# A change to a kernel

A Trainium2 kernel in Tile. Each change is traced through the code before it is run; then its result is given, and at the end why.

## The inputs

From the reference program:

~~~python
D_MODEL = 1024
BATCH = 1
SEQ = 512
DEPTH = 2
N_A_LAYERS = DEPTH // 2
N_B_LAYERS = DEPTH - N_A_LAYERS
MEM_LEN = 256
MEM_HEADS = 4
MEM_HEAD_DIM = 64
MEM_W = MEM_HEADS * MEM_HEAD_DIM
MIX_W = D_MODEL
MAIN_W = MIX_W - MEM_W
GLA_HEADS = 4
GLA_DV = MAIN_W // GLA_HEADS
GLA_DK = GLA_DV // 2
GLA_RANK = 16
GLA_GATE_NORM = 16.0
GLA_CHUNK = 16
NSA_HEADS = 12
NSA_GROUPS = 4
NSA_HEAD_DIM = MAIN_W // NSA_HEADS
NSA_REP = NSA_HEADS // NSA_GROUPS
CMP_BLOCK = 32
CMP_STRIDE = 16
CMP_HIDDEN = 128
SEL_BLOCK = 64
SEL_TOPK = 16
WINDOW = 512
Q_BLOCK = 64
REL_BUCKETS = 32
REL_MAX_DIST = 128
FFN_DIM = 2816
CONV_WIDTH = 3
EPS = 1e-6
GLA_SIZES = (GLA_HEADS * GLA_DK, GLA_HEADS * GLA_DK, GLA_HEADS * GLA_DV, GLA_HEADS * GLA_DV, GLA_RANK, MEM_W)
GLA_IN = sum(GLA_SIZES)
NSA_SIZES = (NSA_HEADS * NSA_HEAD_DIM, NSA_HEADS * 3, MEM_W)
NSA_IN = sum(NSA_SIZES)
SHARED_KV_W = 6 * NSA_GROUPS * NSA_HEAD_DIM
kernel_name = 'hybrid_gla_nsa_yoco_trunk'
~~~

The reference program's inputs, by name, type and shape:

~~~text
x: float32 [1, 512, 1024]
mem: float32 [1, 256, 1024]
norm_mix: float32 [2, 1024]
norm_mem: float32 [2, 1024]
w_mem_kv: float32 [2, 1024, 512]
w_out: float32 [2, 1024, 1024]
norm_ffn: float32 [2, 1024]
w_up: float32 [2, 1024, 5632]
conv_w: float32 [2, 3, 5632]
conv_b: float32 [2, 5632]
w_down: float32 [2, 2816, 1024]
gla_w_in: float32 [1, 1024, 2576]
gla_w_gate_up: float32 [1, 16, 384]
gla_b_gate: float32 [1, 384]
gla_out_norm: float32 [1, 192]
nsa_w_in: float32 [1, 1024, 1060]
kv_norm: float32 [1024]
w_kv_shared: float32 [1024, 1536]
cmp_pos: float32 [2, 32, 64]
cmp_w1: float32 [2, 2048, 128]
cmp_b1: float32 [2, 128]
cmp_w2: float32 [2, 128, 64]
cmp_b2: float32 [2, 64]
rel_bias: float32 [32, 12]
final_norm: float32 [1024]
~~~

## The kernel

This version passes the check below. Parts that the changes do not touch are left out, as marked.

~~~python
import math
from contextlib import ExitStack
import numpy as np
import concourse.bacc as bacc
import concourse.bass as bass
import concourse.tile as tile
from concourse import mybir
from concourse.bass_utils import run_bass_kernel_spmd
from concourse.masks import make_identity
F32 = mybir.dt.float32
FR = mybir.dt.float32r
AF = mybir.ActivationFunctionType
ALU = mybir.AluOpType
AX = mybir.AxisListType
S = 512
D = 1024
KC = 8
MEM = 256
FFN = 2816
NJ = FFN // 128
EPS = 1e-6
BIG = 1e30
GLA_H, DK, DV = 4, 96, 192
V_GAIN = 0
V_TAP = 64
V_CMPB1 = V_TAP + 2 * 44 * 4
V_POS = V_CMPB1 + 2
V_CMPB2 = V_POS + 32
V_GON = V_CMPB2 + 1
V_N = V_GON + 6
def _blocks(w, cols, width=128):
    a = w[:, cols]
    if a.shape[1] < width:
        a = np.concatenate([a, np.zeros((a.shape[0], width - a.shape[1]), a.dtype)], axis=1)
    return a.reshape(-1, 128, width).transpose(1, 0, 2).reshape(128, -1)
# ... lines 36 to 38 left out
    def add(name, a):
        index.setdefault(name, []).append(len(chunks))
        chunks.append(a)
    def moving(name, w, cols, rows):
        a = _blocks(w, cols, len(cols))
        a = a.reshape(128, 8, len(cols))
        for k in range(0, 8, rows):
            add(name, a[:, k:k + rows].reshape(128, -1))
# ... lines 47 to 86 left out
def pack_vectors(i):
# ... lines 88 to 97 left out
    cols.append(np.tile(i["gla_out_norm"][0], 4).reshape(6, 128).T)
# ... lines 99 to 114 left out
    def bucket(d):
        d = np.maximum(d, 0)
        large = 16 + (np.log(np.maximum(d, 1) / 16.0) / math.log(8.0) * 16).astype(np.int64)
        return np.where(d < 16, d, np.minimum(large, 31))
    def onehot(d):
        oh = np.zeros((33, d.size), np.float32)
        oh[np.where(d < 0, 32, bucket(d)), np.arange(d.size)] = 1.0
        return oh
# ... lines 123 to 126 left out
def host_inputs(i):
    wp, index = pack_weights(i)
    gw, nw = i["gla_w_in"][0], i["nsa_w_in"][0]
    arrays = {
# ... lines 131 to 135 left out
        "wgl": np.ascontiguousarray(_blocks(nw, np.arange(768, 804), 36)),
        "gup": np.concatenate([i["gla_w_gate_up"][0], i["gla_w_gate_up"][0], i["gla_b_gate"]]),
        "cw2": np.concatenate([i["cmp_w2"][0], i["cmp_w2"][0], i["cmp_w2"][1]], axis=1),
        "cb2": np.ascontiguousarray(i["cmp_b2"][1:2]),
        "rel": np.ascontiguousarray(i["rel_bias"]),
    }
    arrays.update(shape_constants())
    return arrays, index
class Trunk:
    def __init__(self, nc, tc, ctx, I, out, W):
        self.nc, self.tc, self.I, self.out, self.W = nc, tc, I, out, W
        P = lambda name, bufs, **kw: ctx.enter_context(tc.tile_pool(name=name, bufs=bufs, **kw))
        self.const = P("const", 1)
        self.keep = P("keep", 1)
        self.xp = P("xp", 8)
        self.wraw = P("wraw", 3)
        self.wsp = P("wsp", 3)
        self.tmp = P("tmp", 1)
        self.small = P("small", 4)
        self.psum = P("psum", 1, space=bass.MemoryType.PSUM)
        self.dram = P("dram", 1, space=bass.MemoryType.DRAM)
        self.n = 0
    def t(self, pool, shape, tag, dt=F32, bufs=None):
        self.n += 1
        kw = {} if bufs is None else {"bufs": bufs}
        name = f"{tag}_{self.n}"
        n = math.prod(shape[1:])
        if pool in (self.psum, self.dram, self.small) or n % 64 == 0:
            return pool.tile(shape, dt, tag=tag, name=name, **kw)
        flat = pool.tile([shape[0], (n + 63) // 64 * 64], dt, tag=tag, name=name, **kw)[:, :n]
        dims = "abcd"[:len(shape) - 1]
        return flat.rearrange(f"p ({' '.join(dims)}) -> p {' '.join(dims)}", **dict(zip(dims, shape[1:])))
    def ps(self, tag):
        return self.t(self.psum, [128, 512], tag, bufs={"acc": 2, "sc": 2, "pt": 2, "po": 2}[tag])
    def setup(self):
        nc, I = self.nc, self.I
        self.wlr = self.const.tile([128, 152], F32, tag="wlr", name="wlr")[:, 24:]
        nc.sync.dma_start(self.wlr, I["wlr"])
        self.vec = self.t(self.const, [128, V_N], "vec")
        nc.scalar.dma_start(self.vec, I["vec"])
        self.h = [self.t(self.keep, [128, S], f"h{k}") for k in range(KC)]
        for k in range(KC):
            (nc.scalar if k % 2 else nc.sync).dma_start(self.h[k], I["xT"][128 * k:128 * k + 128, :])
        self.ident = self.t(self.const, [128, 128], "ident")
        make_identity(nc, self.ident)
        self.ones = self.t(self.const, [128, 128], "ones")
        nc.vector.memset(self.ones, 1.0)
        idle = self.ps("pt")
        for _ in range(14):
            nc.tensor.matmul(idle[:, :128], self.ones, self.ones, start=True, stop=True)
        self.mhalf = self.t(self.const, [128, 8], "mhalf")
        nc.scalar.activation(self.mhalf, self.ones[:, :8], AF.Copy, scale=-0.5)
    def gain(self, n, k):
        return self.vec[:, V_GAIN + 8 * n + k:V_GAIN + 8 * n + k + 1]
    def wload(self, i):
        raw = self.t(self.wraw, [128, 1024], "wraw")
        self.nc.sync.dma_start(raw, self.I["wp"][i])
        return raw
    def wget(self, i, gain=None, ks=range(KC)):
        nc = self.nc
        raw = self.wload(i)
        if gain is not None:
            a, n = V_GAIN + 8 * gain + ks[0], len(ks)
            g = self.vec[:, a:a + n].unsqueeze(2).to_broadcast([128, n, 1024 // n])
            v = raw.rearrange("p (k c) -> p k c", k=n)
            nc.gpsimd.tensor_tensor(out=v, in0=v, in1=g, op=ALU.mult)
        wh = self.t(self.wsp, [128, 1024], "wh", FR)
        wl = self.t(self.wsp, [128, 1024], "wl", FR)
        nc.scalar.activation(wh, raw, AF.Copy)
        nc.vector.tensor_tensor(out=wl, in0=raw, in1=wh.bitcast(F32), op=ALU.subtract)
        return wh, wl
    def split(self, src, pool, shape, tag, scale=None):
        hi = self.t(pool, shape, tag + "h", FR)
        lo = self.t(pool, shape, tag + "l", FR)
        self.split_to(hi, lo, src, scale)
        return hi, lo
    def split_to(self, hi, lo, src, scale=None):
        nc = self.nc
        if scale is None:
            nc.scalar.activation(hi, src, AF.Copy)
            nc.vector.tensor_tensor(out=lo, in0=src, in1=hi.bitcast(F32), op=ALU.subtract)
        else:
            nc.scalar.activation(hi, src, AF.Copy, scale=scale)
            nc.vector.scalar_tensor_tensor(out=lo, in0=src, scalar=scale, in1=hi.bitcast(F32), op0=ALU.mult, op1=ALU.subtract)
    def split_x(self, gain, ks=range(KC)):
        for k in ks:
            self.x[k] = self.split(self.h[k], self.xp, [128, S], "x", scale=None if gain is None else self.gain(gain, k))
    def projA(self, ps, w, M=128, N=S, x=None, late=False, at=()):
        wh, wl = w
        x = x or self.x
        steps = [(k, u, i) for k in range(KC) for u, i in ((wh, 0), (wl, 0), (wh, 1))]
        if late:
            steps.sort(key=lambda t: t[1] is wl)
        at = dict(at)
        for n, (k, u, i) in enumerate(steps):
            if n in at:
                at[n]()
            self.nc.tensor.matmul(ps[:M, :N], u[:, M * k:M * k + M], x[k][i][:, :N], start=n == 0, stop=n == 23)
    def projB(self, *a, **kw):
        for _ in self.stepsB(*a, **kw):
            pass
    def stepsB(self, name, first, rows, N, banks, x, gain=None):
        nc = self.nc
        for c in range(KC // rows):
            ks = range(rows * c, rows * c + rows)
            wh, wl = self.wget(self.W[name][first + c], gain, ks)
            for r, k in enumerate(ks):
                xh, xl = x[k]
                a, b = wh[:, N * r:N * r + N], wl[:, N * r:N * r + N]
                for t, ps in enumerate(banks):
                    ts = slice(128 * t, 128 * t + 128)
                    for n, (s_, m_) in enumerate(((xh[:, ts], a), (xh[:, ts], b), (xl[:, ts], a))):
                        nc.tensor.matmul(ps[:, :N], s_, m_, start=k == 0 and n == 0, stop=k == KC - 1 and n == 2)
                    yield
    def sq_step(self, k, src, N, tag=""):
        nc = self.nc
        if k == 0:
            self.sqacc = self.t(self.tmp if not tag else self.mpool, [128, N], "sqacc" + tag, bufs=1)
            nc.scalar.activation(self.sqacc, src, AF.Square)
        else:
            sq = self.t(self.tmp if not tag else self.mpool, [128, N], "sq" + tag, bufs=2)
            nc.scalar.activation(sq, src, AF.Square)
            nc.vector.tensor_tensor(out=self.sqacc, in0=self.sqacc, in1=sq, op=ALU.add)
    def rms_sums(self, N, tag):
        nc, nt = self.nc, N // 128
        ps = self.ps("pt")
        for t in range(nt):
            nc.tensor.matmul(ps[:, t:t + 1], self.sqacc[:, 128 * t:128 * t + 128], self.ones[:, 0:1], start=True, stop=True)
        self.rc = self.t(self.small, [128, nt], "rc" + tag, bufs=2)
        nc.vector.tensor_scalar(self.rc, ps[:, :nt], 1.0 / D, EPS, op0=ALU.mult, op1=ALU.add)
        nc.gpsimd.tensor_tensor(out=self.rc, in0=self.rc, in1=self.mhalf[:, :nt], op=ALU.pow)
    def rms_rows(self, N, tag):
        pb = self.ps("pt")
        for t in range(N // 128):
            self.nc.tensor.transpose(pb[:, 128 * t:128 * t + 128], self.rc[:, t:t + 1].to_broadcast([128, 128]), self.ident)
        self.rb = self.t(self.tmp if not tag else self.mpool, [128, N], "rb" + tag, bufs=1)
        self.nc.scalar.copy(self.rb, pb[:, :N])
    def rms_at(self, first, second, N=S, tag=""):
        return {first: lambda: self.rms_sums(N, tag), second: lambda: self.rms_rows(N, tag)}
    def residual(self, m, ps, gain, split=True):
        nc = self.nc
        nc.vector.tensor_tensor(out=self.h[m], in0=ps, in1=self.h[m], op=ALU.add)
        self.sq_step(m, self.h[m], S)
        if split:
            self.split_x(gain, [m])
    def dup(self, dst, src, lo):
        for r in range(2):
            self.nc.sync.dma_start(dst[64 * r:64 * r + 64], src[lo:lo + 64])
    def stack_k(self, dst, kd):
        nc = self.nc
        nc.scalar.activation(dst, kd, AF.Copy)
        nc.vector.tensor_tensor(out=dst[64:], in0=kd[64:], in1=dst[64:].bitcast(F32), op=ALU.subtract)
    def stack_q(self, qf, pool, qpool, bufs=1):
        out = []
        for hh in range(2):
            qd = self.t(qpool, [128, S], "qd", bufs=2)
            self.dup(qd, qf, 64 * hh)
            out.append([self.t(pool, [128, S], f"Q{c}{hh}", FR, bufs=bufs) for c in "hl"])
            self.split_to(out[hh][0], out[hh][1], qd)
        return out
    def project_q(self, w, rb, pool, bufs=1):
        ps = self.ps("acc")
        self.projA(ps, w)
        qf = self.t(pool, [128, S], "qf", bufs=bufs)
        self.nc.vector.scalar_tensor_tensor(out=qf, in0=ps, scalar=-0.125, in1=rb, op0=ALU.mult, op1=ALU.mult)
        return qf
    def mem_kv(self, l, keep):
        nc, I = self.nc, self.I
        mK = []
        with self.tc.tile_pool(name=f"memp{l}", bufs=2, side="right") as pool:
            mx = []
            self.mpool = pool
            for k in range(KC):
                mt = self.t(pool, [128, MEM], "mt", bufs=3)
                nc.sync.dma_start(mt, I["memT"][128 * k:128 * k + 128, :])
                self.sq_step(k, mt, MEM, "m")
                mh = self.t(pool, [128, MEM], f"mh{k}", FR, bufs=1)
                ml = self.t(pool, [128, MEM], f"ml{k}", FR, bufs=1)
                self.split_to(mh, ml, mt, self.gain(2 + l, k))
                mx.append((mh, ml))
            pk = [self.ps("acc") for _ in range(2)]
            self.projA(pk[0], self.wget(self.W[f"memk{l}"][0]), N=MEM, x=mx, at={12: lambda: self.rms_sums(MEM, "m")})
            self.projA(pk[1], self.wget(self.W[f"memk{l}"][1]), N=MEM, x=mx, at={8: lambda: self.rms_rows(MEM, "m")})
            rc, rb = self.rc, self.rb
            for m in range(2):
                ps = pk[m]
                kf = self.t(pool, [128, MEM], "mkf", bufs=1)
                nc.vector.tensor_tensor(out=kf, in0=ps[:, :MEM], in1=rb, op=ALU.mult)
                for hh in range(2):
                    kd = self.t(pool, [128, MEM], "mkd")
                    self.dup(kd, kf, 64 * hh)
                    K = self.t(keep, [128, MEM], f"mK{2 * m + hh}", FR, bufs=1)
# ... lines 328 to 335 left out
    def mem_att(self, qfs, pool, mK, mV, mo, first, fill, qpool):
        nc = self.nc
        Q, P, PT = {}, {}, {}
# ... lines 339 to 354 left out
        def turn(m, qt):
            ts = slice(128 * qt, 128 * qt + 128)
            if qt == 0:
                PT[m] = [self.t(pool, [128, 2, S], f"mPT{hh}", bufs=1) for hh in range(2)]
            for hh in range(2):
                pt = self.ps("pt")
                for kt in range(2):
                    nc.tensor.transpose(pt[:, 128 * kt:128 * kt + 128], P[m, qt][:, hh, 128 * kt:128 * kt + 128], self.ident)
                eng = nc.vector.tensor_copy if hh else nc.scalar.copy
                eng(PT[m][hh][:, :, ts], pt[:, :256].rearrange("p (k t) -> p k t", k=2))
        def out(m):
            po = self.ps("pt")
            for kt in range(2):
                for hh in range(2):
                    g = 2 * m + hh
                    nc.tensor.matmul(po[64 * hh:64 * hh + 64, :], mV[:, kt, 64 * g:64 * g + 64], PT[m][hh][:, kt, :], start=kt == 0, stop=kt == 1)
            self.split_to(mo[m][0], mo[m][1], po)
        Q[0] = self.stack_q(qfs[0], pool, qpool)
        first()
        for m in range(2):
            for qt in range(4):
                scores(m, qt)
                if m and not qt:
                    out(0)
                if qt == 3 and not m:
                    Q[1] = self.stack_q(qfs[1], pool, qpool)
                if qt:
                    turn(m, qt - 1)
                fill()
            turn(m, 3)
            fill()
        out(1)
    def gla_layer(self):
        nc, I, tc = self.nc, self.I, self.tc
        with ExitStack() as outer:
            pool = outer.enter_context(tc.tile_pool(name="gla", bufs=1))
            mo = [tuple(self.t(pool, [128, S], f"mo{m}{c}", FR) for c in "hl") for m in range(2)]
            qk = self.t(pool, [DK, 4, 2, 4, 128], "qk")
            la2 = self.t(pool, [128, 4, 2, 384], "la2", FR)
            lev = self.t(pool, [128, 512], "lev", FR)
            v = self.t(pool, [128, 4, 768], "v")
            gnh = self.t(pool, [128, 6], "gnh")
            nc.vector.tensor_scalar_mul(gnh, self.vec[:, V_GON:V_GON + 6], 0.5)
            with tc.tile_pool(name="glap", bufs=1) as pp:
                wg = self.t(pp, [128, 8, 32], "wg", FR)
                wlr = self.wlr.rearrange("p (k c) -> p k c", k=8)
                self.split_to(wg[:, :, :16], wg[:, :, 16:], wlr)
                self.split_x(0)
                ps = self.ps("po")
                for k in range(KC):
                    for i in range(2):
                        nc.tensor.matmul(ps[:32], wg[:, k], self.x[k][i], start=k + i == 0, stop=k == KC - 1 and i == 1)
                early = [self.wget(self.W[name][j]) for j, name in ((0, "glak"), (0, "glaq"), (1, "glak"))]
                for k in range(KC):
                    self.sq_step(k, self.h[k], S)
                def queries_keys(i):
                    j, r = divmod(i, 2)
                    if i < 3:
                        qp = qps[i]
                    else:
                        qp = self.ps("sc" if i == 3 else "acc")
                        self.projA(qp, self.wget(self.W[("glak", "glaq")[r]][j]))
                    sc = DK ** -0.5 if r else 1.0
                    for lo, hi, dst in ((0, DK, qk[:, :, r, j, :]), (DK, 128, qk[32 * j:32 * j + 32, :, r, 3, :])):
                        nc.vector.scalar_tensor_tensor(out=dst, in0=qp[lo:hi].rearrange("p (c t) -> p c t", c=4), scalar=sc,
                                                       in1=rb[lo:hi].rearrange("p (c t) -> p c t", c=4), op0=ALU.mult, op1=ALU.mult)
                qps = [self.ps(tag) for tag in ("acc", "acc", "sc")]
                for i in range(3):
                    self.projA(qps[i], early[i], late=i == 0, at=self.rms_at(0, 12) if i == 2 else ())
                rc, rb = self.rc, self.rb
                for i in range(4):
                    queries_keys(i)
                gup = self.t(pp, [128, 384], "gup")
                nc.gpsimd.memset(gup, 0.0)
                nc.sync.dma_start(gup[:33], I["gup"])
                lev0 = self.t(pp, [128, 512], "lev0")
                nc.sync.dma_start(lev0, I["c_lev"])
                lr = self.t(pp, [128, S], "lr")
                nc.gpsimd.memset(lr, 1.0)
                nc.vector.tensor_tensor(out=lr[:32], in0=ps[:32], in1=rb[:32], op=ALU.mult)
                la = self.t(pp, [128, 4, 384], "la")
                lad = self.t(pp, [128, 4, 2, 384], "lad")
                pz = []
                for c in range(4):
                    z = self.ps("pt" if c >= 2 else "po")
                    nc.tensor.matmul(z[:, :384], lr[:, 128 * c:128 * c + 128], gup, start=True, stop=True)
                    nc.scalar.activation(la[:, c, :], z[:, :384], AF.Abs)
                    pz.append(z)
                nc.scalar.activation(la, la, AF.Exp, scale=-1.0)
                nc.scalar.activation(la, la, AF.Ln, bias=self.ones[:, 0:1])
                for c in range(4):
                    nc.vector.scalar_tensor_tensor(out=la[:, c, :], in0=pz[c][:, :384], scalar=0.0, in1=la[:, c, :],
                                                   op0=ALU.min, op1=ALU.subtract)
                for b in range(2):
                    for r in range(2):
                        nc.sync.dma_start(lad[64 * r:64 * r + 64, :, b, :], la[64 * b:64 * b + 64])
                nc.gpsimd.tensor_copy(lev, lev0)
                for i in (4, 5):
                    queries_keys(i)
                for c in range(4):
                    nc.scalar.activation(la2[:, c], lad[:, c], AF.Copy)
                    nc.vector.tensor_tensor(out=la2[64:, c], in0=lad[64:, c], in1=la2[64:, c].bitcast(F32), op=ALU.subtract)
            with tc.tile_pool(name="memk0", bufs=1, side="right") as mk:
                mK, mV = self.mem_kv(0, mk)
                with tc.tile_pool(name="mema0", bufs=1, side="right") as mp:
                    qfs = [self.project_q(self.wget(self.W["glamq"][m]), rb, mp, bufs=2) for m in range(2)]
                    def values():
                        for g, (rows, N) in enumerate(((2, 512), (4, 256))):
                            pv = [self.ps("acc" if t < 2 else "po") for t in range(4)]
                            yield from self.stepsB("glav", 4 * g, rows, N, pv, self.x)
                            for t in range(4):
                                nc.scalar.activation(v[:, t, 512 * g:512 * g + N], pv[t][:, :N], AF.Copy, scale=rc[:, t:t + 1])
                    vs = values()
                    upto = lambda n: lambda: [next(vs, None) for _ in range(n)]
                    self.mem_att(qfs, mp, mK, mV, mo, upto(8), upto(6), mp)
                    for _ in vs:
                        pass
            with tc.tile_pool(name="glac", bufs=2) as cp:
# ... lines 473 to 476 left out
                for C in Cs:
                    nc.gpsimd.memset(C[64:, :64], 0.0)
                sgT = [self.t(cp, [128, S], f"sg{f}", bufs=1) for f in range(6)]
                main = [None] * 6 + mo
                def gates():
                    for f in range(6):
                        wh, wl = self.wget(self.W["glag"][f])
                        ps = self.ps("acc")
                        for k in range(KC):
                            ws = slice(128 * k, 128 * k + 128)
                            xh, xl = self.x[k]
                            for i, (a, b) in enumerate(((wh, xh), (wl, xh), (wh, xl))):
                                nc.tensor.matmul(ps, a[:, ws], b, start=k + i == 0, stop=k == KC - 1 and i == 2)
                                if k < KC - 1 or i < 2:
# ... lines 491 to 497 left out
                def gated(n, fs):
                    for f in fs:
                        pt = self.ps("pt")
                        for i in range(2):
                            nc.tensor.transpose(pt[:, 128 * i:128 * i + 128], v[:, 2 * n + i, 128 * f:128 * f + 128], self.ident)
                        g = sgT[f][:, half(n)]
                        nc.vector.scalar_tensor_tensor(out=g, in0=pt[:, :256], scalar=gnh[:, f:f + 1], in1=g, op0=ALU.mult, op1=ALU.mult)
                def parts(n, fs):
                    for f in fs:
                        if main[f] is None:
                            main[f] = (self.t(self.xp, [128, S], "xh", FR), self.t(self.xp, [128, S], "xl", FR))
                        self.split_to(main[f][0][:, half(n)], main[f][1][:, half(n)], sgT[f][:, half(n)])
                def exps(c, E, h):
                    for b in range(2):
                        pe = self.ps("sc")
                        nc.tensor.matmul(pe[:DK], la2[:, c, b, DK * h:DK * h + DK], lev, start=True, stop=True)
                        nc.scalar.activation(E[:, :, h, 64 * b:64 * b + 64], pe[:DK].rearrange("p (a t) -> p a t", a=8), AF.Exp, scale=1.0 / 16.0)
# ... lines 515 to 536 left out
                def front(c, h, E, x1, tot):
                    pa = self.ps("pt")
# ... lines 539 to 546 left out
                    C = Cs[(4 * c + h) % 3]
# ... lines 548 to 574 left out
                def norm(c, p, ss, pos):
                    for i in range(2):
                        h = 2 * p + i
                        nc.scalar.activation(v[:, c, DV * h:DV * h + DV], pos[i][:, :DV], AF.Copy, scale=ss[:, i:i + 1])
                out_w, out_ps = {}, {}
                def first_parts(m):
                    out_w[m] = self.wget(self.W["out0"][m])
                    out_ps[m] = self.ps("acc" if m < 2 else "sc")
                    yield from self.out_part(out_ps[m], out_w[m], main, (6, 7), True)
                def work():
                    yield from gates()
                    gated(0, (5,))
                    for f in range(6):
                        parts(0, (f,))
                    for m in range(2):
                        yield from first_parts(m)
                    for m in range(2):
                        yield from self.out_part(out_ps[m], out_w[m], main, range(6), False, half(0))
# ... lines 593 to 595 left out
                def norms():
                    while late:
                        norm(*late.pop())
                def backs(c, p, fr, n, now):
                    ss = self.t(self.small, [128, 2], "oss")
                    pos = []
                    for i in range(2):
                        pos.append(back(c, 2 * p + i, *now, fr[i], ss))
                        fill(n)
                    nc.vector.tensor_scalar(ss, ss, 1.0 / DV, EPS, op0=ALU.mult, op1=ALU.add)
                    nc.gpsimd.tensor_tensor(out=ss, in0=ss, in1=self.mhalf[:, :2], op=ALU.pow)
                    late.append((c, p, ss, pos))
# ... lines 608 to 613 left out
                for c in range(4):
# ... lines 615 to 617 left out
                    if more:
                        new = decayed()
                        E = new[0]
# ... lines 621 to 648 left out
                for m in (2, 3):
                    for _ in first_parts(m):
                        pass
                    for _ in self.out_part(out_ps[m], out_w[m], main, range(6), False, half(0)):
                        pass
                norms()
                gated(1, (3, 4, 5))
                parts(1, (3, 4, 5))
                for m in range(4):
                    for _ in self.out_part(out_ps[m], out_w[m], main, range(6), False, half(1)):
                        pass
                    self.residual(m, out_ps[m], 4)
            self.w_out(0, main, first=4)
    def out_part(self, ps, w, main, ks, start, cols=slice(0, S)):
        stop = cols.stop == S and not start
        for k in ks:
            o = slice(128 * k, 128 * k + 128)
            for i, (a, b) in enumerate(((w[0], main[k][0]), (w[1], main[k][0]), (w[0], main[k][1]))):
                self.nc.tensor.matmul(ps[:, cols], a[:, o], b[:, cols], start=start and i == 0 and k == ks[0], stop=stop and k == 5 and i == 2)
                yield
    def w_out(self, l, main, first=0, lead=3):
        ws, banks = {}, {}
        def part(m, ks, start):
            for _ in self.out_part(banks[m], ws[m], main, ks, start):
                pass
        for m in range(first, 8):
            if m == first:
                for n in range(m, m + lead if not first else m + 1):
                    ws[n] = self.wget(self.W[f"out{l}"][n])
                    banks[n] = self.ps("acc" if n - first < 2 else "sc")
                    part(n, (6, 7), True)
            elif m not in ws:
                ws[m] = self.wget(self.W[f"out{l}"][m])
                banks[m] = self.ps("acc")
                part(m, (6, 7), True)
            part(m, range(6), False)
            self.residual(m, banks[m], 4 + l)
    def ffn(self, l, last):
        nc = self.nc
        with self.tc.tile_pool(name=f"ffn{l}", bufs=2) as pool:
            if last:
                self.hg = []
            ah = [self.t(pool, [128, S], f"ah{j}", FR, bufs=1) for j in range(NJ)]
            al = [self.t(pool, [128, S], f"al{j}", FR, bufs=1) for j in range(NJ)]
            for j in range(NJ):
                hc, pu = [], []
                for half in range(2):
                    pu.append(self.ps("acc"))
                    self.projA(pu[half], self.wget(self.W[f"up{l}"][2 * j + half]), at=self.rms_at(0, 12) if j == 0 and half else ())
                if not last and j == 0:
                    self.bias_rows(pool)
                rb = self.rb
                for half in range(2):
                    ps = pu[half]
                    col = V_TAP + 176 * l + 4 * (22 * half + j)
                    tap = lambda i: self.vec[:, col + i:col + i + 1]
                    u = self.t(pool, [128, S], "u")
                    nc.vector.tensor_tensor(out=u, in0=ps, in1=rb, op=ALU.mult)
                    c = self.t(pool, [128, S], f"hc{half}")
                    nc.scalar.activation(c, u, AF.Identity, scale=tap(2), bias=tap(3))
                    nc.vector.scalar_tensor_tensor(out=c[:, 1:], in0=u[:, :S - 1], scalar=tap(1), in1=c[:, 1:], op0=ALU.mult, op1=ALU.add)
                    nc.vector.scalar_tensor_tensor(out=c[:, 2:], in0=u[:, :S - 2], scalar=tap(0), in1=c[:, 2:], op0=ALU.mult, op1=ALU.add)
                    hc.append(c)
                nc.scalar.activation(hc[0], hc[0], AF.Silu)
                nc.vector.tensor_tensor(out=hc[0], in0=hc[0], in1=hc[1], op=ALU.mult)
                self.split_to(ah[j], al[j], hc[0])
            w = None
            for m in range(7 if last else 8):
                ps = self.ps("acc")
                n = 0
                for k in range(NJ):
                    b = m * NJ + k
                    if b % 8 == 0:
                        w = self.wget(self.W[f"down{l}"][b // 8])
                    o = slice(128 * (b % 8), 128 * (b % 8) + 128)
                    for a, x in ((w[0], ah[k]), (w[1], ah[k]), (w[0], al[k])):
                        nc.tensor.matmul(ps, a[:, o], x, start=n == 0, stop=n == 3 * NJ - 1)
                        n += 1
                if last:
                    nc.vector.tensor_tensor(out=self.h[m], in0=ps, in1=self.h[m], op=ALU.add)
                    self.sq_step(m, self.h[m], S)
                    self.hg.append(self.t(self.xp, [128, S], "xh"))
                    nc.scalar.activation(self.hg[m], self.h[m], AF.Copy, scale=self.gain(7, m))
                else:
                    self.residual(m, ps, None)
            if last:
                self.ends(ah, al, w)
    def ends(self, ah, al, w):
        nc = self.nc
        ws, b0 = {7 * NJ // 8: w}, 7 * NJ
        for c in range(b0 // 8 + 1, 22):
            ws[c] = self.wget(self.W["down1"][c])
        h = self.h[7]
        self.hg.append(self.t(self.xp, [128, S], "xh"))
        sq = self.t(self.tmp, [128, S], "sq", bufs=2)
        tile = lambda t: slice(128 * t, 128 * t + 128)
        sums = self.ps("pt")
        turned, rc, last = {}, {}, []
        banks = {(0, 0): "po", (1, 0): "po", (0, 1): "sc", (1, 1): "pt", (2, 0): "acc", (3, 0): "acc", (2, 1): "po", (3, 1): "po"}
        def turn(t, half):
            turned[t, half] = self.ps(banks[t, half])
            for k in range(4 * half, 4 * half + 4):
                ins = nc.tensor.transpose(turned[t, half][:, 128 * (k % 4):128 * (k % 4) + 128], self.hg[k][:, tile(t)], self.ident)
                if last and half:
                    self.tc.add_manual_dep(ins.ins, last[0].ins.name, mybir.DependencyInfo(mybir.DependencyClass.NoSync, mybir.DependencyReason.DATA), reason="order")
        def norm(c):
            for t in (2 * c, 2 * c + 1):
                nc.tensor.matmul(sums[:, t:t + 1], self.sqacc[:, tile(t)], self.ones[:, 0:1], start=True, stop=False)
                last[:] = [nc.tensor.matmul(sums[:, t:t + 1], sq[:, tile(t)], self.ones[:, 0:1], start=False, stop=True)]
            rc[c] = self.t(self.small, [128, 2], "rc", bufs=2)
            nc.vector.tensor_scalar(rc[c], sums[:, 2 * c:2 * c + 2], 1.0 / D, EPS, op0=ALU.mult, op1=ALU.add)
            nc.gpsimd.tensor_tensor(out=rc[c], in0=rc[c], in1=self.mhalf[:, :2], op=ALU.pow)
        def put(c):
            for t in (2 * c, 2 * c + 1):
                y = self.t(self.wraw, [128, D], "wraw") if t < 3 else self.t(self.wsp, [128, D], "wh")
                r = rc[c][:, t - 2 * c:t - 2 * c + 1]
                nc.scalar.activation(y[:, :512], turned[t, 0], AF.Copy, scale=r)
                nc.vector.tensor_scalar_mul(y[:, 512:], turned[t, 1], r)
                if t < 3:
                    nc.sync.dma_start(self.out[tile(t), :], y)
                else:
                    nc.scalar.dma_start(self.out[tile(t), :512], y[:, :512])
                    nc.sync.dma_start(self.out[tile(t), 512:], y[:, 512:])
        def half(c, at):
            cs = slice(256 * c, 256 * c + 256)
            ps = self.ps(("acc", "sc")[c])
            n = 0
            for k in range(NJ):
                if k in at:
                    at[k]()
                wh, wl = ws[(b0 + k) // 8]
                o = slice(128 * ((b0 + k) % 8), 128 * ((b0 + k) % 8) + 128)
                for a, x in ((wh, ah[k]), (wl, ah[k]), (wh, al[k])):
                    nc.tensor.matmul(ps[:, :256], a[:, o], x[:, cs], start=n == 0, stop=n == 3 * NJ - 1)
                    n += 1
            nc.vector.tensor_tensor(out=h[:, cs], in0=ps[:, :256], in1=h[:, cs], op=ALU.add)
            nc.scalar.activation(sq[:, cs], h[:, cs], AF.Square)
            nc.vector.tensor_scalar_mul(self.hg[7][:, cs], h[:, cs], self.gain(7, 7))
        half(0, {14: lambda: turn(0, 0), 18: lambda: turn(1, 0)})
        half(1, {5: lambda: norm(0), 6: lambda: turn(0, 1), 8: lambda: turn(1, 1), 10: lambda: put(0), 14: lambda: turn(2, 0), 18: lambda: turn(3, 0)})
        norm(1)
        turn(2, 1)
        turn(3, 1)
        put(1)
    def bias_rows(self, pool):
        nc, I = self.nc, self.I
        tb = self.t(pool, [33, 12], "tb", bufs=1)
        nc.vector.memset(tb, BIG)
        tb0 = self.t(pool, [32, 12], "tb0", bufs=1)
        nc.scalar.dma_start(tb0, I["rel"])
        nc.vector.tensor_scalar_mul(tb[:32], tb0, -1.0)
        ohr = self.t(pool, [33, 1024], "ohr", bufs=1)
        nc.scalar.dma_start(ohr, I["c_ohr"])
        self.vs = self.t(pool, [12, 1024], "vs", bufs=1)
        for a in range(2):
            ps = self.ps("pt")
            nc.tensor.matmul(ps[:12, :], tb, ohr[:, 512 * a:512 * a + 512], start=True, stop=True)
            nc.vector.tensor_copy(self.vs[:, 512 * a:512 * a + 512], ps[:12, :])
        self.vecd = self.t(self.dram, [12, 1024], "vecd")
        nc.scalar.dma_start(self.vecd, self.vs)
    def nsa_layer(self):
        nc, I, tc = self.nc, self.I, self.tc
        GKV, GMIX = 6, 1
        with ExitStack() as outer:
            pool = outer.enter_context(tc.tile_pool(name="nsa", bufs=1))
            mo = [tuple(self.t(pool, [128, S], f"mo{m}{c}", FR) for c in "hl") for m in range(2)]
            K = [self.t(pool, [128, 2, S], f"K{g}", FR) for g in range(4)]
            V = self.t(pool, [128, 4, 8, 64], "V")
            kcT = self.t(pool, [128, 4, 32], "kcT")
            vcz = [self.t(pool, [128, 2, 64], f"vcz{g}") for g in range(2)]
            for g in range(2):
                nc.gpsimd.memset(vcz[g], 0.0)
            gates = self.t(pool, [128, 4, 36], "gates")
            cmask = self.t(pool, [128, 32], "cmask")
            nc.scalar.dma_start(cmask, I["c_cmask"])
            with tc.tile_pool(name="nsap", bufs=2) as pp:
                T = [self.t(pp, [128, 4, S], f"T{j}", bufs=1) for j in range(2)]
                for j in range(2):
                    pk = []
                    for m in range(2):
                        pk.append(self.ps("acc"))
                        self.projA(pk[m], self.wget(self.W["kvc"][2 * j + m], GKV), at=self.rms_at(0, 12) if m and not j else ())
                    rc, rb = self.rc, self.rb
                    for m in range(2):
                        ps = pk[m]
                        kf = self.t(pp, [128, S], "kf")
                        nc.vector.tensor_tensor(out=kf, in0=ps, in1=rb, op=ALU.mult)
                        for hh in range(2):
                            g = 2 * m + hh
                            nc.sync.dma_start(T[j][0:64, g, :], kf[64 * hh:64 * hh + 64, :])
                            nc.sync.dma_start(T[j][64:128, g, 0:S - 1], kf[64 * hh:64 * hh + 64, 1:S])
                wgl = self.t(pp, [128, 288], "wgl", bufs=1)
                nc.sync.dma_start(wgl, I["wgl"])
                v_ = wgl.rearrange("p (k c) -> p k c", k=8)
                nc.gpsimd.tensor_tensor(out=v_, in0=v_, in1=self.vec[:, V_GAIN + 8 * GMIX:V_GAIN + 8 * GMIX + 8].unsqueeze(2).to_broadcast([128, 8, 36]),
                                        op=ALU.mult)
                w = self.t(pp, [128, 8, 100], "wglf", FR, bufs=1)
                nc.gpsimd.memset(w.bitcast(F32), 0.0)
                self.split_to(w[:, :, :36], w[:, :, 64:], v_)
                both = self.t(pp, [100, 36], "both", bufs=1)
                nc.gpsimd.memset(both, 0.0)
                for lo in (0, 64):
                    nc.gpsimd.tensor_copy(both[lo:lo + 36], self.ident[lo:lo + 36, lo:lo + 36])
                ps = self.ps("acc")
                for k in range(KC):
                    for i in range(2):
                        nc.tensor.matmul(ps[:100], w[:, k], self.x[k][i], start=k + i == 0, stop=k == KC - 1 and i == 1)
                gt = self.t(pp, [100, S], "gt", bufs=1)
                nc.vector.tensor_tensor(out=gt, in0=ps[:100], in1=rb[:100], op=ALU.mult)
                ps = self.ps("pt")
# ... lines 859 to 887 left out
                for j in range(2):
                    w1 = [self.wload(self.W[f"cmpw1{j}"][c]) for c in range(2)]
                    TP = []
# ... lines 891 to 914 left out
                    ps = self.ps("pt")
# ... lines 916 to 930 left out
            qp = outer.enter_context(tc.tile_pool(name="nsaq", bufs=1))
# ... lines 932 to 934 left out
            def pe(ins):
                if last:
                    tc.add_manual_dep(ins.ins, last[0].ins.name, mybir.DependencyInfo(mybir.DependencyClass.NoSync, mybir.DependencyReason.DATA),
                                      reason="order")
                last[:] = [ins]
# ... lines 940 to 969 left out
            def scores(s):
                a, qts = steps[s]
                for hh in range(2):
# ... lines 973 to 975 left out
                    for j, qt in enumerate(qts):
                        n = 128 * (qt + 1)
                        ts = slice(128 * qt, 128 * qt + 128)
                        P = Ps[a, qt, hh] = self.t(wp, [128, 2, n], f"P{qt}", bufs=2)
                        bias = bass.AP(tensor=st.tensor, offset=st.offset + 383 + n, ap=[st.ap[0], [-1, n]])
                        mn = self.t(self.small, [128, 2], "smn", bufs=6)
                        for brs in ((0, 1),) if qt < 2 else ((0,), (1,)):
# ... lines 983 to 989 left out
                            if qt == qts[1] and brs[-1]:
# ... lines 991 to 994 left out
                                for i, t in enumerate(qts):
                                    P = Ps[a, t, hh]
# ... lines 997 to 999 left out
            with ExitStack() as ms:
                mk = ms.enter_context(tc.tile_pool(name="memk1", bufs=1, side="right"))
                mK, mV = self.mem_kv(1, mk)
                wp = outer.enter_context(tc.tile_pool(name="nsaw", bufs=1))
                mp = ms.enter_context(tc.tile_pool(name="mema1", bufs=1, side="right"))
                qfs = [self.project_q(self.wget(self.W["nsamq"][m], GMIX), rb, mp, bufs=2) for m in range(2)]
                def values():
                    pv = [self.ps("acc" if t < 2 else "po") for t in range(4)]
                    yield from self.stepsB("nsav", 0, 2, 512, pv, self.x, GKV)
                    for t in range(4):
                        nc.scalar.activation(V[:, t], pv[t].rearrange("p (a d) -> p a d", d=64), AF.Copy, scale=rc[:, t:t + 1])
# ... lines 1011 to 1031 left out
            with tc.tile_pool(name="nsac", bufs=2) as cp:
# ... lines 1033 to 1065 left out
                    pt = self.ps("pt")
# ... lines 1067 to 1070 left out
                def weights_t(s):
                    a, qts = steps[s]
                    for hh in range(2):
                        for qt in qts:
                            n = 128 * (qt + 1)
                            P = Ps.pop((a, qt, hh))
                            PT = PTs[a, qt, hh] = self.t(cp, [128, 2, n], f"PT{qt}")
# ... lines 1078 to 1085 left out
                def values(s):
# ... lines 1087 to 1090 left out
                    for qt in qts:
                        ts = slice(128 * qt, 128 * qt + 128)
                        T = [PTs.pop((a, qt, hh)) for hh in range(2)]
# ... lines 1094 to 1139 left out
    def build(self):
        nc = self.nc
        self.x = [None] * KC
        self.setup()
        self.gla_layer()
        self.ffn(0, False)
        self.nsa_layer()
        self.ffn(1, True)
def build(arrays, index):
    nc = bacc.Bacc("TRN2", target_bir_lowering=False, num_devices=1)
    I = {n: nc.dram_tensor(f"in_{n}", a.shape, mybir.dt.from_np(a.dtype), kind="ExternalInput").ap() for n, a in arrays.items()}
    out = nc.dram_tensor("out", (S, D), F32, kind="ExternalOutput").ap()
    with tile.TileContext(nc) as tc, ExitStack() as ctx:
        Trunk(nc, tc, ctx, I, out, index).build()
    return nc
def kernel(**inputs):
    arrays, index = host_inputs({k: np.asarray(v) for k, v in inputs.items()})
    nc = build(arrays, index)
    r = run_bass_kernel_spmd(nc, [{f"in_{n}": a for n, a in arrays.items()}], core_ids=[0])
    return np.ascontiguousarray(r.results[0]["out"])[None]
~~~

## The check

Each version is built for the chip and then run in the instruction-level simulator with its race detector on. The run must end, and the outputs must be finite and agree with the reference within bounds. A version can fail by a data race, a semaphore race, a deadlock, NaN or inf, wrong values, a read of memory that it has not written, or a refusal by the build. The simulator fills memory that was never written with NaN and refuses most reads of bytes that still belong to an earlier tile. Tile gives a tile its slot at its first write; tiles of one tag take their slots in the order in which the code first writes them, while other ready work may be reordered; a deadlock over slots is found when the kernel is built.

## Change 1, to the kernel above

~~~diff
--- before.py
+++ after.py
@@ -183,6 +183,8 @@
         idle = self.ps("pt")
         for _ in range(14):
             nc.tensor.matmul(idle[:, :128], self.ones, self.ones, start=True, stop=True)
+        self.ones_d = self.t(self.const, [128, 128], "ones_d", FR)
+        nc.scalar.activation(self.ones_d, self.ones, AF.Copy, scale=1.0 / D)
         self.mhalf = self.t(self.const, [128, 8], "mhalf")
         nc.scalar.activation(self.mhalf, self.ones[:, :8], AF.Copy, scale=-0.5)
     def gain(self, n, k):
@@ -247,7 +249,7 @@
                     for n, (s_, m_) in enumerate(((xh[:, ts], a), (xh[:, ts], b), (xl[:, ts], a))):
                         nc.tensor.matmul(ps[:, :N], s_, m_, start=k == 0 and n == 0, stop=k == KC - 1 and n == 2)
                     yield
-    def sq_step(self, k, src, N, tag=""):
+    def sq_step(self, k, src, N, tag="", wide=False):
         nc = self.nc
         if k == 0:
             self.sqacc = self.t(self.tmp if not tag else self.mpool, [128, N], "sqacc" + tag, bufs=1)
@@ -255,7 +257,10 @@
         else:
             sq = self.t(self.tmp if not tag else self.mpool, [128, N], "sq" + tag, bufs=2)
             nc.scalar.activation(sq, src, AF.Square)
-            nc.vector.tensor_tensor(out=self.sqacc, in0=self.sqacc, in1=sq, op=ALU.add)
+            if wide and k == 1:
+                nc.vector.scalar_tensor_tensor(out=self.sqacc, in0=self.sqacc, scalar=EPS * D / 128, in1=sq, op0=ALU.add, op1=ALU.add)
+            else:
+                nc.vector.tensor_tensor(out=self.sqacc, in0=self.sqacc, in1=sq, op=ALU.add)
     def rms_sums(self, N, tag):
         nc, nt = self.nc, N // 128
         ps = self.ps("pt")
@@ -270,12 +275,22 @@
             self.nc.tensor.transpose(pb[:, 128 * t:128 * t + 128], self.rc[:, t:t + 1].to_broadcast([128, 128]), self.ident)
         self.rb = self.t(self.tmp if not tag else self.mpool, [128, N], "rb" + tag, bufs=1)
         self.nc.scalar.copy(self.rb, pb[:, :N])
+    def rms_wide(self):
+        nc = self.nc
+        parts = (self.t(self.tmp, [128, S], "sq", FR, bufs=2), self.t(self.tmp, [128, S], "sq", FR, bufs=2))
+        self.split_to(*parts, self.sqacc)
+        ps = self.ps("pt")
+        for i, p in enumerate(parts):
+            nc.tensor.matmul(ps, self.ones_d, p, start=i == 0, stop=i == 1)
+        self.rb = self.t(self.tmp, [128, S], "rb", bufs=1)
+        nc.scalar.copy(self.rb, ps)
+        nc.gpsimd.tensor_tensor(out=self.rb, in0=self.rb, in1=self.mhalf[:, 0:1].to_broadcast([128, S]), op=ALU.pow)
     def rms_at(self, first, second, N=S, tag=""):
         return {first: lambda: self.rms_sums(N, tag), second: lambda: self.rms_rows(N, tag)}
     def residual(self, m, ps, gain, split=True):
         nc = self.nc
         nc.vector.tensor_tensor(out=self.h[m], in0=ps, in1=self.h[m], op=ALU.add)
-        self.sq_step(m, self.h[m], S)
+        self.sq_step(m, self.h[m], S, wide=gain is not None)
         if split:
             self.split_x(gain, [m])
     def dup(self, dst, src, lo):
@@ -396,14 +411,16 @@
             gnh = self.t(pool, [128, 6], "gnh")
             nc.vector.tensor_scalar_mul(gnh, self.vec[:, V_GON:V_GON + 6], 0.5)
             with tc.tile_pool(name="glap", bufs=1) as pp:
-                wg = self.t(pp, [128, 8, 32], "wg", FR)
+                wg = self.t(pp, [128, 8, 96], "wg", FR)
                 wlr = self.wlr.rearrange("p (k c) -> p k c", k=8)
-                self.split_to(wg[:, :, :16], wg[:, :, 16:], wlr)
+                nc.gpsimd.memset(wg.bitcast(F32), 0.0)
+                self.split_to(wg[:, :, :16], wg[:, :, 16:32], wlr)
+                nc.gpsimd.tensor_copy(wg[:, :, 64:], wg[:, :, :32].bitcast(F32))
                 self.split_x(0)
                 ps = self.ps("po")
                 for k in range(KC):
                     for i in range(2):
-                        nc.tensor.matmul(ps[:32], wg[:, k], self.x[k][i], start=k + i == 0, stop=k == KC - 1 and i == 1)
+                        nc.tensor.matmul(ps[:96], wg[:, k], self.x[k][i], start=k + i == 0, stop=k == KC - 1 and i == 1)
                 early = [self.wget(self.W[name][j]) for j, name in ((0, "glak"), (0, "glaq"), (1, "glak"))]
                 for k in range(KC):
                     self.sq_step(k, self.h[k], S)
@@ -426,18 +443,25 @@
                     queries_keys(i)
                 gup = self.t(pp, [128, 384], "gup")
                 nc.gpsimd.memset(gup, 0.0)
-                nc.sync.dma_start(gup[:33], I["gup"])
+                for lo in (0, 64):
+                    nc.sync.dma_start(gup[lo:lo + 33], I["gup"])
+                gus = self.split(gup[:97], pp, [97, 384], "gup")
                 lev0 = self.t(pp, [128, 512], "lev0")
                 nc.sync.dma_start(lev0, I["c_lev"])
                 lr = self.t(pp, [128, S], "lr")
                 nc.gpsimd.memset(lr, 1.0)
-                nc.vector.tensor_tensor(out=lr[:32], in0=ps[:32], in1=rb[:32], op=ALU.mult)
+                lrs = self.t(pp, [128, S], "lrs", FR)
+                for lo in (0, 64):
+                    nc.vector.tensor_tensor(out=lr[lo:lo + 32], in0=ps[lo:lo + 32], in1=rb[lo:lo + 32], op=ALU.mult)
+                nc.scalar.activation(lrs[:97], lr[:97], AF.Copy)
+                nc.vector.tensor_tensor(out=lrs[64:97], in0=lr[64:97], in1=lrs[64:97].bitcast(F32), op=ALU.subtract)
                 la = self.t(pp, [128, 4, 384], "la")
                 lad = self.t(pp, [128, 4, 2, 384], "lad")
                 pz = []
                 for c in range(4):
                     z = self.ps("pt" if c >= 2 else "po")
-                    nc.tensor.matmul(z[:, :384], lr[:, 128 * c:128 * c + 128], gup, start=True, stop=True)
+                    for i, g in enumerate(gus):
+                        nc.tensor.matmul(z[:, :384], lrs[:97, 128 * c:128 * c + 128], g, start=i == 0, stop=i == 1)
                     nc.scalar.activation(la[:, c, :], z[:, :384], AF.Abs)
                     pz.append(z)
                 nc.scalar.activation(la, la, AF.Exp, scale=-1.0)
@@ -694,7 +718,7 @@
                 hc, pu = [], []
                 for half in range(2):
                     pu.append(self.ps("acc"))
-                    self.projA(pu[half], self.wget(self.W[f"up{l}"][2 * j + half]), at=self.rms_at(0, 12) if j == 0 and half else ())
+                    self.projA(pu[half], self.wget(self.W[f"up{l}"][2 * j + half]), at={4: self.rms_wide} if j == 0 and half else ())
                 if not last and j == 0:
                     self.bias_rows(pool)
                 rb = self.rb
@@ -792,17 +816,25 @@
         put(1)
     def bias_rows(self, pool):
         nc, I = self.nc, self.I
-        tb = self.t(pool, [33, 12], "tb", bufs=1)
-        nc.vector.memset(tb, BIG)
-        tb0 = self.t(pool, [32, 12], "tb0", bufs=1)
-        nc.scalar.dma_start(tb0, I["rel"])
-        nc.vector.tensor_scalar_mul(tb[:32], tb0, -1.0)
-        ohr = self.t(pool, [33, 1024], "ohr", bufs=1)
-        nc.scalar.dma_start(ohr, I["c_ohr"])
+        tb = self.t(pool, [128, 128], "tb", bufs=1)
+        nc.vector.memset(tb, 0.0)
+        tb0 = self.t(pool, [128, 12], "tb0", bufs=1)
+        oh0 = self.t(self.wraw, [128, 1024], "wraw")
+        nc.gpsimd.memset(oh0, 0.0)
+        for lo in (0, 64):
+            nc.scalar.dma_start(tb0[lo:lo + 32], I["rel"])
+            nc.scalar.dma_start(oh0[lo:lo + 33], I["c_ohr"])
+            nc.vector.memset(tb[lo + 32:lo + 33, :12], BIG)
+            nc.vector.tensor_scalar_mul(tb[lo:lo + 32, :12], tb0[lo:lo + 32], -1.0)
+        tbs = self.t(pool, [128, 128], "tbs", FR, bufs=1)
+        nc.scalar.activation(tbs[:97], tb[:97], AF.Copy)
+        nc.vector.tensor_tensor(out=tbs[64:97], in0=tb[64:97], in1=tbs[64:97].bitcast(F32), op=ALU.subtract)
+        ohr = self.t(self.wsp, [128, 1024], "wh", FR)
+        nc.scalar.activation(ohr[:97], oh0[:97], AF.Copy)
         self.vs = self.t(pool, [12, 1024], "vs", bufs=1)
         for a in range(2):
             ps = self.ps("pt")
-            nc.tensor.matmul(ps[:12, :], tb, ohr[:, 512 * a:512 * a + 512], start=True, stop=True)
+            nc.tensor.matmul(ps, tbs[:97], ohr[:97, 512 * a:512 * a + 512], start=True, stop=True)
             nc.vector.tensor_copy(self.vs[:, 512 * a:512 * a + 512], ps[:12, :])
         self.vecd = self.t(self.dram, [12, 1024], "vecd")
         nc.scalar.dma_start(self.vecd, self.vs)
~~~

### Trace

1. The hunks, in order.
- `setup`: new const tile `ones_d` [128,128] FR = 1/1024.
- `sq_step`: with `wide` and k == 1, adds `EPS * D / 128` into `sqacc`.
- `rms_wide`: two "sq" tiles (bufs 2), one "pt" bank, a new "rb" tile, a GpSimd `pow`.
- `residual`: `wide=gain is not None`.
- `wg` grows to [128,8,96]; the "po" matmul writes `ps[:96]`.
- `gup` loaded at partitions 0 and 64 and split into "guph"/"gupl" [97,384]; new `lrs`; two matmuls per `z` with K = 97.
- `ffn`: `rms_wide` at step 4 replaces `rms_at(0, 12)`.
- `bias_rows`: `tb` [128,128], `tb0` [128,12], `oh0` on "wraw", `tbs`, `ohr` on "wh"; FR matmul with K = 97, M = 128.

2. Does EPS enter exactly once per norm? `residual(m, out_ps[m], 4)` for m = 0..3 and `w_out` (`4 + l`) pass a gain, so `wide` holds before both `ffn` calls. At m = 1 each partition gains 1e-6·1024/128 = 8e-6. The matmul with `ones_d` sums 128 partitions and divides by 1024: 128·8e-6/1024 = 1e-6, plus the mean square. `ffn(0)` ends with `residual(m, ps, None)`, so the `rms_sums` of `nsa_layer` adds EPS itself. The last `ffn` calls `sq_step` without `wide`. The counts agree.

3. `ones_d`: 1/1024 is a power of two, exact under any mantissa rounding. It is written in `setup`, ahead of the first read in `ffn`.

4. Slots in `rms_wide`. The last earlier "sq" tiles (m = 6, 7) are released once their adds into `sqacc` finish, and `split_to` reads `sqacc` after those adds. Both parts then take the two slots and are released after two matmuls. `sq` in `ends` comes later. The new "rb" (bufs 1) needs the old `rb` released: its readers are `queries_keys`, the `lr` multiplies, `project_q`, the `kf` multiplies after the `kvc` projections, `gt` and projections in left-out lines, all in the layer before. None of them needs `ffn` work, so no cycle forms. The "pt" matmul writes 512 columns, one bank, while the open group of `pu[1]` sits in an "acc" bank, so its written-bits are untouched.

5. Does dropping `rms_sums` in `ffn` leave a stale `rc`? `ffn` reads only `self.rb`; `ends` builds its own `rc[c]`; `nsa_layer` runs `rms_at(0, 12)` before `rc, rb = self.rc, self.rb`. Nothing reads the stale name.

6. The `pow`: `rb` is copied to SBUF by ScalarE first, so GpSimd sees no PSUM operand. Every output partition holds the same column sums, the layout `rms_rows` gave. `mhalf[:, 0:1].to_broadcast([128, S])` is a free step of 0, as in `wget`'s `g`. Values are positive, hence finite.

7. `wg`: memset to 0, hi in columns 0..15, lo in 16..31, copy into 64..95; 32..63 stay 0. `ps[:96]` rows 0..31 and 64..95 hold the same result, rows 32..63 zero. The first matmul has `start` and covers three quadrants; all 16 matmuls write the same rows. The memset goes through `wg.bitcast(F32)`, the form `nsa_layer` uses on `w`.

8. The gate product, row by row. `lr` is 1.0, then rows 0..31 and 64..95 take `ps * rb`. `lrs` rows 0..32 hold hi (row 32 = 1), rows 33..63 hold 1, rows 64..95 hold lo, row 96 holds 1 − 1 = 0. `gup` rows 0..32 and 64..96 hold the data (16 + 16 + 1 = 33 rows), rows 33..63 are 0 from the memset. The sum is hi·g + bias + 0 + lo·g + 0·bias, and `guph + gupl` gives g. The bias counts once. All 97 rows of both operands are written before the read. Accesses start at 0, or at 64 with 32 or 33 rows; both SBUF inputs of each Vector instruction start at the same partition.

9. PSUM tags around `z`: c = 0 takes the second "po" slot, c = 1 waits for `ps`, whose readers are now two multiplies ahead of it. c = 2, 3 use "pt". Each `z` group is start, stop within one bank. No wait points forward.

10. `bias_rows` partitions. For lo = 0: `tb[32:33, :12]` memset, `tb[0:32]` scaled. For lo = 64: `tb[96:97]`, `tb[64:96]`. Starts are 0, 32, 64, 96. `tb0` rows 32..63 and 96..127 are never written and never read. `tb` is zeroed in full, so `tbs[:97]` has all 128 columns written. `oh0` is zeroed, rows 0..32 and 64..96 loaded; Tile orders the DMAs after the memset. `ohr[:97]` is fully written, and the one-hot values are exact.

11. The BIG rows: row 32 holds hi(1e30), row 96 holds 1e30 − hi, finite. A masked column sums to 1e30; an unmasked one gets 0·finite = 0. The copy reads `ps[:12]` only, and those rows were written.

12. Slots for `oh0` and `ohr`. `bias_rows` runs after both j = 0 projections. "wraw" (3 slots): `oh0` follows raws 0, 1 and is released after its one activation. "wh" (3 slots): order wh0, wh1, `ohr`, wh2; `ohr` waits on an out0 tile whose matmuls come earlier, and is released after two "pt" matmuls and does not depend on j = 1. The "pt" order is `rms_wide`, a = 0, a = 1; a = 1 waits on the ScalarE copy to `rb`, which precedes it in code.

13. Space, per partition. Standing pools, `small` aside: xp 32 KiB, wraw 12, wsp 24, keep 16, tmp 8, const about 3.5 with `ones_d` (+512 B): about 96 KiB. `ffn`: ah/al 88, u 4, hc 8 = 100. `bias_rows` loses `ohr` 4096 B and gains about 256 + 512 B, so it falls to about 5.3 KiB; the total, `small` aside, is near 201 of about 208, lower than before. `gla` holds 8 + 8 + 12 + 2 + 12 = 42; `glap` grows by 2048 + 3072 + 2048 B to about 32 KiB; the total is near 170. The `nsa` and `glac` pools are partly left out, so their totals cannot be formed; they see +512 B only.

14. Remaining risks. The Trainium skill does not say how FR matmuls treat K = 97, nor whether a GpSimd copy may write FR; `gpsimd.tensor_copy(lev, lev0)` is that copy's exact form, and the values copied into `wg[:, :, 64:]` are already rounded. The +512 B in unseen pools is possible trouble, not shown. The riskiest new access is the 97-row read of `lrs` and `gus`, closed by `memset(lr, 1.0)` and `memset(gup, 0.0)` before the copies of `[:97]`. No printed line gives a certain fault, so the forecast is a pass.

Verdict before the run: it passes the check (chance of passing: 77 in 100).

### Result

The version passed the check.

## Why change 1 passed

A near version was refused by the build:

~~~text
ValueError: I-2754 (InstTensorTensor): ins[0], tensor 'pt_561_2750', is in PSUM, which the Pool engine (nc.gpsimd) cannot read or write, and the compiler refuses it. Issue this instruction on nc.vector or nc.scalar, or give it a tensor in SBUF
  line 1176, in build: self.ffn(0, False)
  line 720, in ffn: self.projA(pu[half], self.wget(self.W[f"up{l}"][2 * j + half]), at={4: self.rms_wide} if j == 0 and half else ())
  line 234, in projA: at[n]()
  line 286, in rms_wide: nc.gpsimd.tensor_tensor(out=self.rb, in0=ps, in1=self.mhalf[:, 0:1].to_broadcast([128, S]), op=ALU.pow)
~~~

From that version to this one:

~~~diff
--- before.py
+++ after.py
@@ -284,5 +284,6 @@
             nc.tensor.matmul(ps, self.ones_d, p, start=i == 0, stop=i == 1)
         self.rb = self.t(self.tmp, [128, S], "rb", bufs=1)
-        nc.gpsimd.tensor_tensor(out=self.rb, in0=ps, in1=self.mhalf[:, 0:1].to_broadcast([128, S]), op=ALU.pow)
+        nc.scalar.copy(self.rb, ps)
+        nc.gpsimd.tensor_tensor(out=self.rb, in0=self.rb, in1=self.mhalf[:, 0:1].to_broadcast([128, S]), op=ALU.pow)
     def rms_at(self, first, second, N=S, tag=""):
         return {first: lambda: self.rms_sums(N, tag), second: lambda: self.rms_rows(N, tag)}
~~~

The easiest place to break was the `pow` in `rms_wide`. The mean squares come out of the `ones_d` matmuls in `ps`, a "pt" bank in PSUM, and the power runs on `nc.gpsimd`. The rule comes from the Trainium skill, "PSUM — Partial Sum Buffer", which gives GpSimd neither a read nor a write of PSUM, and the message states the same rule.

The line that keeps it right is `nc.scalar.copy(self.rb, ps)`. It moves the sums into `rb`, an SBUF tile of `self.tmp`, so `pow` reads `in0=self.rb`. The near version lacked that copy and passed `in0=ps`. The build refused I-2754 because ins[0], `pt_561_2750`, is in PSUM, at the `at[n]()` call inside `self.ffn(0, False)`.

The older `rms_sums` also runs `pow` on GpSimd. There `nc.vector.tensor_scalar(self.rc, ps[:, :nt], 1.0 / D, EPS, ...)` evacuates PSUM first. `rms_wide` moved the scale into `ones_d` and EPS into `sqacc` (128·8e-6/1024 = 1e-6), which removed that Vector step and left the copy as the only move out of PSUM.

The 97-row matmuls hold because `memset(lr, 1.0)`, `memset(gup, 0.0)`, `memset(tb, 0.0)` and `memset(oh0, 0.0)` write rows 33..63 before the copies of `[:97]`. A run on the chip: not run.

The trace in hindsight. Step 6 decided it: the ScalarE copy leaves GpSimd no PSUM operand, the line the near version lacked. Step 14 ranked the 97-row reads as riskier.

Step 13 miscounts two sizes. `qk` is `[DK, 4, 2, 4, 128]` in F32, 16 KiB per partition and not 8, so `gla` holds about 50 KiB and the total with `glap` is near 178 KiB, not 170. `const` is about 4.3 KiB, not 3.5. The totals still stay below about 208 KiB.

Step 4 rested partly on left-out readers of `rb`, and step 13 could not total `nsa` and `glac`. The pass settles, for the build and simulator only, K = 97 FR matmuls, the GpSimd copy into FR, the extra 512 B and the slot orders.

To carry over. When a change folds a scale or bias into a matmul and drops the Vector instruction that read PSUM, check the memory of every operand of the next `nc.gpsimd` instruction; if one that it reads is in PSUM, ScalarE or VectorE must move it into SBUF first, or the instruction must be issued on `nc.vector` or `nc.scalar`.
